# A change to a kernel

A Trainium2 kernel in raw Bass. Each change is traced through the code before it is run; then its result is given, and at the end why.

## The inputs

From the reference program:

~~~python
D_MODEL = 1024
BATCH = 1
SEQ = 512
DEPTH = 1
CHUNK = 64
Q_BLOCK = 128
NORM_EPS = 1e-6
MLA_HEADS = 8
MLA_Q_RANK = 384
MLA_KV_RANK = 256
MLA_NOPE = 64
MLA_ROPE = 32
MLA_QK_DIM = MLA_NOPE + MLA_ROPE
MLA_V = 64
ROPE_THETA = 10000.0
FOX_HEADS = 8
FOX_HEAD_DIM = 64
FOX_WIDTH = FOX_HEADS * FOX_HEAD_DIM
SSM_HEADS = 16
SSM_HEAD_DIM = 64
SSM_INNER = SSM_HEADS * SSM_HEAD_DIM
SSM_GROUPS = 2
SSM_STATE = 128
SSM_CONV = 4
SSM_XBC = SSM_INNER + 2 * SSM_GROUPS * SSM_STATE
D_FF = 2816
FFN_CONV = 3
N_BRANCH = 3
MLA_OUT = MLA_HEADS * MLA_V
MLA_IN = MLA_Q_RANK + MLA_KV_RANK + MLA_ROPE
FOX_IN = 3 * FOX_WIDTH + FOX_HEADS
SSM_IN = SSM_INNER + SSM_XBC + SSM_HEADS
GATE_IN = N_BRANCH * D_MODEL
D_IN = MLA_IN + FOX_IN + SSM_IN + GATE_IN
PLE_DIM = 256
BRANCH_WIDTH = D_MODEL // 2
N_BRANCH_2 = 4
SG_BLOCK = 128
SG_GROUPS = 4
SG_WIDTH = BRANCH_WIDTH
GLA_HEADS = 4
GLA_DK = 64
GLA_DV = BRANCH_WIDTH // GLA_HEADS
GLA_RANK = 16
GLA_TAU = 16.0
ATT_HEADS = 8
ATT_BAND = 9
def setup_inputs(seed=0):
    out = dict(first_inputs(seed))
    for name, value in second_inputs(seed + 1).items():
        if name != "x":
            out[name + "_2"] = value
    return out
def setup_inputs(seed=0):
    import zlib
    import numpy as np
    out = dict(_drawn_inputs(seed))
    spreads = {}
    factors = {'norm_mix_g': 3.041,
     'b_gate': 8.0,
     'mla_q_norm_g': 8.0,
     'mla_kv_norm_g': 8.0,
     'mla_q_gain': 8.0,
     'mla_k_gain': 8.0,
     'fox_q_gain': 8.0,
     'fox_k_gain': 8.0,
     'ssm_conv_b': 22.78,
     'ssm_D': 180.979,
     'ssm_norm_g': 20.242,
     'norm_ffn_g': 3.566,
     'ffn_conv_b': 7.219,
     'sg_ln_g_2': 42.073,
     'sg_ln_b_2': 172.765,
     'gla_b_a_2': 5.881,
     'gla_norm_g_2': 37.459,
     'conv_dw_b_2': 19.132,
     'conv_ln_g_2': 145.233,
     'conv_ln_b_2': 200.0,
     'b_gate_2': 29.6,
     'norm3_g_2': 200.0,
     'b_ple_gate_2': 200.0,
     'norm1_g_2': 2.783,
     'sg_b_2': 29.363,
     'gla_w_a2_2': 3.502,
     'att_rel_bias_2': 24.466,
     'norm2_g_2': 8.0,
     'p_2': 8.0,
     'w_ple_gate_2': 8.0,
     'w_ple_2': 8.0}
    for name, (base, spread) in spreads.items():
        noise = np.random.default_rng([zlib.crc32(name.encode()), seed]).standard_normal(out[name].shape)
        drawn = base * np.exp(spread * noise) if base else spread * noise
        out[name] = __import__('jax').numpy.asarray(drawn.astype(out[name].dtype))
    for name, factor in factors.items():
        out[name] = (out[name] * factor).astype(out[name].dtype)
    return out
~~~

## The kernel

This version passes the check below. Parts that the changes do not touch are left out, as marked.

~~~python
from contextlib import ExitStack
import numpy as np
import concourse.bass as bass
from concourse import mybir
F32 = mybir.dt.float32
F32R = mybir.dt.float32r
I32 = mybir.dt.int32
ALU = mybir.AluOpType
ACT = mybir.ActivationFunctionType
AX = mybir.AxisListType.X
P = 128
EPS = 1e-6
# ... lines 13 to 19 stand in the diff
    KT = DM // P
    ROPE = 32
    NOPE = 64
    DQ = NOPE + ROPE
    HEADS = 8
    HD = 64
    SH = A["ssm_D"].shape[1]
    QR = A["mla_w_uq"].shape[1]
    KVR = A["mla_w_ukv"].shape[1]
    DFF = A["ffn_w_down"].shape[1]
    FT = DFF // P
    FA = FT // 2 + 1
    RING = 3
    SLAB = 256 * KT
    NB = 8
# ... lines 35 to 42 left out
    first, second = ([(n, *x) for x in branch_order(4)] for n in range(2))
# ... lines 44 to 50 left out
    with ExitStack() as ctx:
        def sb(name, shape, dt=F32):
            return ctx.enter_context(nc.sbuf_tensor(name, shape, dt))
        def sem(name):
            return ctx.enter_context(nc.semaphore(name))
        with ExitStack() as again:
            spare_r = again.enter_context(nc.sbuf_tensor("spare_r", [P, NT * DM], F32R))
        X = sb("X", [P, NT, DM])
# ... lines 59 to 69 left out
        WH = sb("WH", [P, RING, SLAB], F32R)
        with ExitStack() as again:
            WL = again.enter_context(nc.sbuf_tensor("WL", [P, RING, SLAB], F32R))
# ... lines 73 to 78 stand in the diff
        ident = sb("ident", [P, P])
        ones = sb("ones", [P, P])
        with ExitStack() as again:
# ... lines 82 to 84 left out
        stat = sb("stat", [P, 64])
# ... lines 86 to 99 left out
        ps = [ctx.enter_context(nc.psum_tensor(f"ps{i}", [P, 512], F32)) for i in range(NB)]
        def split_at(off, *shape):
            return at(off, *shape, area=arena_r)
# ... lines 103 to 119 left out
        def gate_tile(tag, i, c):
            if tag == "G2" and i == 0:
                return at(18432, 4, S)[:, c, :]
            G = gate_places(tag)[0]
# ... lines 124 to 128 left out
        def plain(ap):
            return ap.bitcast(F32)
        def at(off, *shape, area=None):
            n = int(np.prod(shape))
            v = (arena if area is None else area)[:, off:off + n]
            if len(shape) == 1:
                return v
            names = "abcd"[:len(shape)]
            return v.rearrange(f"p ({' '.join(names)}) -> p {' '.join(names)}",
                               **{c: s for c, s in zip(names, shape)})
        def bc(ap, shape):
            return ap.to_broadcast(shape)
        pe_done = sem("pe_done")
        bank_free = [sem(f"bank_free{b}") for b in range(NB)]
        slab_in = [sem(f"slab_in{b}") for b in range(RING)]
        slab_hi = sem("slab_hi")
        slab_lo = sem("slab_lo")
        slab_piece = sem("slab_piece")
        hi_ready = sem("hi_ready")
# ... lines 148 to 160 left out
        ple_in = sem("ple_in")
# ... lines 162 to 174 left out
        xn_ready = sem("xn_ready")
# ... lines 176 to 201 left out
        prod_ready = sem("prod_ready")
# ... lines 203 to 206 left out
        h_ready = sem("h_ready")
# ... lines 208 to 232 left out
        xw_ready = sem("xw_ready")
# ... lines 234 to 239 stand in the diff
        def param(name, ap, n):
            start = place[-1][1] + place[-1][2] if place else 0
            if start // P != (start + n - 1) // P:
# ... lines 243 to 248 stand in the diff
            n = (s // 2 % NT + 1) * P
# ... lines 250 to 300 left out
        HOME, DONE = {}, {}
        slabs = []
        release = []
        stage_slabs = []
        stage_done = []
        XN, JUNK = 16384, 20480
# ... lines 307 to 314 left out
        slab_of = {}
        def use(eng, name):
            eng.wait_ge(pe_done, DONE[name])
            return ps[HOME[name][0]]
        def freed(ins, name):
            ins.then_inc(bank_free[HOME[name][0]], 1)
# ... lines 321 to 330 stand in the diff
        @block.tensor
        def _(pe):
            parts = [0]
            def bank(name, counted=True, pinned=None, hold=False):
                if pinned is None:
                    pinned = ring.pop(0)
                    if not hold:
                        ring.append(pinned)
                HOME[name] = (pinned, uses[pinned])
                if counted:
                    DONE[name] = len(DONE) + 1
                slab_of[name] = len(slabs) - 1
                if uses[pinned]:
                    pe.wait_ge(bank_free[pinned], uses[pinned])
                uses[pinned] += 1
                return ps[pinned]
            ring, uses = list(range(NB)), [0] * NB
            def slab(kt, cols, *pieces):
                i = len(slabs)
# ... lines 350 to 362 stand in the diff
                    for k in range(kt):
                        sl = slice(c0 + c * P, c0 + (c + 1) * P)
                        mm = product(b[:, :], [x[:, k, sl] for x in w], src(k), k == 0, k == kt - 1)
                    mm.then_inc(pe_done, 1)
                    if between is not None and c == tiles // 2 - 1:
                        between()
            def gemm_t(name, w, kt, c0, n, src, half=0):
                for t in range(NT):
                    b = bank((name, t, half))
                    for k in range(kt):
                        mm = product(b[:, 0:n], src(k, t), [x[:, k, c0:c0 + n] for x in w], k == 0, k == kt - 1)
# ... lines 374 to 419 left out
            def gemm_f_by_halves(name, w, tiles, between=None):
                banks = [bank((name, c), counted=False) for c in range(tiles)]
                for half in range(2):
# ... lines 423 to 426 left out
                    cols = slice(half * S // 2, (half + 1) * S // 2)
                    for k in range(KT):
                        normed(k, half)
                        for c in range(tiles):
                            mm = product(banks[c][:, cols], [x[:, k, c * P:(c + 1) * P] for x in w],
                                         [HH[:, k, cols], HL[:, k, cols]], k == 0, k == KT - 1)
                            if half == 1 and k == KT - 1:
                                mm.then_inc(pe_done, 1)
# ... lines 435 to 442 stand in the diff
            def norm_half(half):
                tag, n, _ = norm_now
                pe.wait_ge(xn_ready, NT * n + 2 * half + 2)
                for i in range(KT // 2):
                    b = bank((tag, half, i))
# ... lines 448 to 454 stand in the diff
                    tag, j, pair, t = step_of(tags, step)
# ... lines 456 to 614 left out
            def pe_ssm():
# ... lines 616 to 624 left out
                SS, EB = at(19456, S), at(25088, NT, P)
# ... lines 626 to 746 left out
            def pe_wout(tag, name, need, off):
                mg = pair(off, KT)
                full = A[name][0].rearrange("(k p) n -> p k n", p=P)
                asked = [0]
                def src(k, t):
                    if asked[0] <= k:
                        pe.wait_ge(merged_ready, need - KT + k + 1)
                        asked[0] = k + 1
                    return [m[:, k, t * P:(t + 1) * P] for m in mg]
                for half in range(2):
                    gemm_t_long(tag, full, 512 * half, src, half)
            def pe_down(tag, name, k0, kn, need):
                full = A[name][0].rearrange("(k p) n -> p k n", p=P)
                ht = pair(0, kn)
                asked = [0]
                def src(k, t):
                    if asked[0] <= k:
                        pe.wait_ge(h_ready, need - kn + k + 1)
                        asked[0] = k + 1
                    return [h[:, k, t * P:(t + 1) * P] for h in ht]
                for half in range(2):
                    gemm_t_long(tag, full, 512 * half, src, half, k0, kn)
# ... lines 769 to 903 left out
            def pe_convin():
                for j in range(2):
                    for name, c in (("cg", 4624), ("ca", 4112)):
# ... lines 907 to 909 left out
                        else:
                            gemm_f(name, w, KT, 0, 2, hn, 2 * j)
                        slab_read()
            def column_sums(name, src, nth):
# ... lines 914 to 927 stand in the diff
                def beside(t):
                    if t == 1:
                        norm_half(1)
                    if t == 3:
                        pe.wait_ge(ple_in, 16)
# ... lines 933 to 949 left out
                for t in range(NT):
                    b = bank(("pg", t, 1))
                    for k in range(KT):
                        if t == 0 and k == 4:
                            ws.append(slab(4, 512, full[:, 4:8, 512:1024]))
                        mm = product(b[:, :], hnt(k, t), [x[:, k % 4, :] for x in ws[k // 4]], k == 0, k == KT - 1)
                    mm.then_inc(pe_done, 1)
                slab_read()
            program = {
                "init": lambda: (pe_init(), norm("n1", 0)), "mla": pe_mla,
                "ssm": pe_ssm, "gates1": pe_gates1,
                "wout1": lambda: (pe_wout("wo1", "w_out", 8, 8192), norm("n2", 1)), "ffn1a": lambda: pe_ffn1(0, FA),
# ... lines 962 to 970 stand in the diff
                stage_slabs.append(len(slabs) - 1)
                stage_done.append(len(DONE))
        @block.sync
        def _(sp):
            def parameters():
                sp.wait_ge(rows_zero, 1)
# ... lines 977 to 983 left out
                sp.dma_start(kgr[:, :], A["mla_k_gain"][0, NOPE:DQ].partition_broadcast(P)).then_inc(small_in, 16)
                sp.dma_start(drow[:, :], A["ssm_D"][0].partition_broadcast(P)).then_inc(small_in, 16)
                sp.dma_start(hb[32:32 + HEADS, 0:1], A["fox_b_f"].rearrange("l h -> h l"), allow_slow_non_contiguous=True).then_inc(small_in, 16)
                sp.dma_start(hb[96:96 + SH, 1:2], A["ssm_dt_bias"].rearrange("l h -> h l"), allow_slow_non_contiguous=True).then_inc(small_in, 16)
                sp.dma_start(hb[0:SH, 2:3], A["ssm_A_log"].rearrange("l h -> h l"), allow_slow_non_contiguous=True).then_inc(small_in, 16)
# ... lines 989 to 995 stand in the diff
                        sp.dma_start(X[:, t, :], xr[:, t, :]).then_inc(x_in[t], 16)
                    for ap, start, n in first_params[1:]:
                        sp.dma_start(rows[start % P:start % P + n, start // P, 0:ap.shape[1]], ap)\
# ... lines 999 to 1003 left out
                dst = W[:, i % RING, 0:kt * cols].rearrange("p (k n) -> p k n", k=kt)
# ... lines 1005 to 1121 left out
        def _(act):
            chain = [0]
            roots = [0]
            made = [0]
            def split(upto):
# ... lines 1127 to 1135 stand in the diff
                sl = slice(q * n, q * n + n)
                act.wait_ge(slab_in[j % RING], 16 * loaded(j))
                ins = act.activation(WH[:, j % RING, sl], W[:, j % RING, sl], ACT.Copy)
# ... lines 1139 to 1143 left out
            def result(name):
                split(slab_of[name] + 1)
                return use(act, name)
# ... lines 1147 to 1154 left out
            def act_init():
                xr = A["x"][0].rearrange("(t p) d -> p t d", p=P)
# ... lines 1157 to 1168 stand in the diff
                        b = use(act, (f"n{n + 1}", half, k // 2))
                        act.activation(HH[:, k, cols], b[:, k % 2 * 256:k % 2 * 256 + 256], ACT.Copy,
                                       scale=pcol(gain, k)).then_inc(hi_ready, 1)
                if tag is None:
# ... lines 1173 to 1182 left out
                    for t in range(2, NT):
                        act.wait_ge(x_in[t], 16)
                        square(t, n)
# ... lines 1186 to 1199 stand in the diff
                for now in range(steps + LAG):
# ... lines 1201 to 1426 left out
            def act_only_splits(tag):
                for half in range(2):
                    split(slab_of[tag, 0, half] + 1)
# ... lines 1430 to 1436 left out
                def high(i):
                    act.wait_ge(prod_ready, i + 1)
                    act.activation(hh[:, i - i0, :], p[:, i % 2, :], ACT.Copy).then_inc(hi_ready, 1)
# ... lines 1440 to 1545 left out
            def act_convin():
                G = at(8192, 4, S)
# ... lines 1548 to 1551 left out
            def act_conv_squares():
                y, sq = at(CONV, 4, S), at(18432, 4, S)
                for c in range(4):
                    act.wait_ge(conv_centred, c + 1)
                    act.activation(sq[:, c, :], y[:, c, :], ACT.Square).then_inc(conv_squared, 1)
            def act_conv_out():
                y = at(CONV, 4, S)
                for c in range(4):
# ... lines 1560 to 1582 stand in the diff
                wp = slab_of["pp", 0, 0]
                split(wp)
                for k in range(2):
                    b = use(act, ("pT", k))
                    act.activation(pt[:, k, :], b[:, :], ACT.Copy).then_inc(hi_ready, 1)
# ... lines 1588 to 1614 left out
            program = {
# ... lines 1616 to 1618 left out
                "ffn1a": lambda: act_ffn1(0, FA),
                "down1a": lambda: act_only_splits("dn1a"), "ffn1b": lambda: act_ffn1(FA, FT),
# ... lines 1621 to 1629 stand in the diff
                    program[s]()
# ... lines 1631 to 1633 left out
        def _(dve):
            chain = [0]
            roots = [0]
            made = [0]
            highs = [0]
            def split(upto):
                while made[0] < min(upto + 1, len(slabs)):
# ... lines 1641 to 1649 stand in the diff
                n = slabs[j][0] * slabs[j][1] // 4
                sl = slice(q * n, q * n + n)
# ... lines 1652 to 1661 left out
            def result(name):
                split(slab_of[name] + 1)
                return use(dve, name)
            def copied(name):
                split(slab_of[name] + 1)
                taken(dve, name)
            def high():
                highs[0] += 1
                dve.wait_ge(hi_ready, highs[0])
# ... lines 1671 to 1725 left out
            def scaled(t, nth, dst):
                dve.wait_ge(norm_root, NT * NORMS[nth] + t + 1)
                link(dve.reciprocal(stat[:, t:t + 1], stat[:, t:t + 1]))
                return dve.tensor_scalar(dst, X[:, t, :], stat[:, t:t + 1], None, ALU.mult)
            def dve_norm(n, gain, tag=None):
                def lows(half, k0=0, k1=KT):
                    cols = slice(half * S // 2, (half + 1) * S // 2)
                    for k in range(k0, k1):
# ... lines 1734 to 1741 left out
                            ins.then_inc(norm_low, 1)
# ... lines 1743 to 1749 stand in the diff
                    b = use(dve, "gain")
# ... lines 1751 to 1761 left out
                    lows(1)
# ... lines 1763 to 1779 stand in the diff
                def least(step):
                    tag, j, pair, t = step_of(tags, step)
                    n = (t + 1) * P
                    for s in (2 * j, 2 * j + 1):
# ... lines 1784 to 1787 left out
                        freed(dve.tensor_tensor_reduce(out=weights(p, s), in0=b[:, 0:n],
                                                       in1=mask(tag, 2 * pair + s % 2)[:, S - n:S],
                                                       scale=1.0, scalar=3.0e38, op0=ALU.add, op1=ALU.min,
                                                       accum_out=rowneg[:, s:s + 1]), (tag, "S", s))
# ... lines 1792 to 1809 left out
                    src = backwards(b[:, :]) if tag == "band" else in_tiles(b[:, :])
# ... lines 1811 to 1913 left out
                freed(dve.tensor_scalar(Ka[:, :, :, HD + 1], f, -1.0, None, ALU.mult), "FT")
# ... lines 1915 to 1952 left out
            def dve_ssm():
                raw, acc = at(20480, 2, 516), at(21512, 3, S)
                xt, Bt = at(12288, NT, DM), at(18432, NT, 256)
                SS, EB = at(19456, S), at(25088, NT, P)
# ... lines 1957 to 2021 left out
                M, U = at(23552, 3, 4, P), split_at(25088, S)
# ... lines 2023 to 2165 left out
            def add(tag, t, half):
                b = result((tag, t, half))
                sl = slice(half * 512, (half + 1) * 512)
                freed(dve.tensor_tensor(X[:, t, sl], X[:, t, sl], b[:, :], ALU.add), (tag, t, half))
            def dve_add(tag):
                for half in range(2):
                    for t in range(NT):
                        add(tag, t, half)
# ... lines 2174 to 2372 left out
            def dve_conv_norm():
# ... lines 2374 to 2376 left out
                dve.wait_ge(conv_root_ready, 1)
# ... lines 2378 to 2397 stand in the diff
                th, tl = split_at(0, 2, S), split_at(2 * S, 2, S)
# ... lines 2399 to 2407 left out
                def added(t, half):
                    sl = slice(half * 512, half * 512 + 512)
                    dve.tensor_tensor(X[:, t, sl], X[:, t, sl], g[:, half, t, :], ALU.add).then_inc(ple_added, 1)
# ... lines 2411 to 2427 left out
                for t in range(NT):
# ... lines 2429 to 2437 left out
                    dve.tensor_scalar(X[:, t, :], xf[:, t, :], stat2[:, t:t + 1], None, ALU.mult).then_inc(x_ready, 1)
            program = {
                "init": lambda: (dve_init(), dve_norm(0, "mix_g")), "mla": dve_mla,
                "ssm": dve_ssm, "gates1": dve_gates1, "wout1": lambda: dve_norm(1, "ffn_g", "wo1"),
                "ffn1a": lambda: dve_ffn1(0, FA),
# ... lines 2443 to 2451 stand in the diff
                    program[s]()
                split(stage_slabs[k] + 2)
# ... lines 2454 to 2472 left out
~~~

## The check

Each version is built for the chip and then run in the instruction-level simulator with its race detector on. The run must end, and the outputs must be finite and agree with the reference within bounds. A version can fail by a data race, a semaphore race, a deadlock, NaN or inf, wrong values, a read of memory that it has not written, or a refusal by the build. The simulator fills memory that was never written with NaN and refuses most reads of bytes that still belong to an earlier tile.

## Change 1, to the kernel above

~~~diff
--- before.py
+++ after.py
@@ -13,7 +13,7 @@
 NEG = -1e30
 STOP = None
 STAGES = ["init", "mla", "ssm", "gates1", "wout1", "ffn1a", "down1a", "ffn1b", "down1b",
-          "convin", "band", "sgu", "gla", "gates2", "wout2", "ff2a", "down2a", "ff2b", "down2b", "ple"]
+          "convin", "band", "sgu", "gla", "gates2", "wout2", "ffn2", "ple"]
 def build(nc, A, out):
     S, DM = A["x"].shape[1:]
     NT = S // P
@@ -73,6 +73,9 @@
         W = sb("W", [P, RING, SLAB])
         with ExitStack() as again:
             arena_r = again.enter_context(nc.sbuf_tensor("arena_r", [P, AREA], F32R))
+        with ExitStack() as again:
+            again.enter_context(nc.sbuf_tensor("before_slots", [P, 14336], F32))
+            slots_r = again.enter_context(nc.sbuf_tensor("slots_r", [P, 8192], F32R))
         arena = sb("arena", [P, AREA])
         par = sb("par", [P, 6 * P])
         rows = sb("rows", [P, 6, P])
@@ -234,6 +237,15 @@
         xd_ready = sem("xd_ready")
         ssm_rs = sem("ssm_rs")
         ple_gates_ready = sem("ple_gates_ready")
+        b11_in, b12_in, b21_in, b22_in = sem("b11_in"), sem("b12_in"), sem("b21_in"), sem("b22_in")
+        f1_in = [sem(f"f1_in{j}") for j in range(4)]
+        t1_made, t2_made, t3_made, t4_made = sem("t1_made"), sem("t2_made"), sem("t3_made"), sem("t4_made")
+        part_done = sem("part_done")
+        chain_read = sem("chain_read")
+        squared = sem("squared")
+        s1_made, s2_made, s3_made, s4_made = sem("s1_made"), sem("s2_made"), sem("s3_made"), sem("s4_made")
+        form_hi = sem("form_hi")
+        a_forms, b_forms, c_forms = sem("a_forms"), sem("b_forms"), sem("c_forms")
         rel_dram = nc.dram_tensor("rel_dram", [HEADS, 640], F32, kind="Internal").ap()
         col = {}
         place = []
@@ -243,6 +255,11 @@
                 start = (start // P + 1) * P
             place.append((ap, start, n))
             col[name] = start
+        def win(c0, c1, name="w_in"):
+            return A[name][0, :, c0:c1].rearrange("(k p) n -> p k n", p=P)
+        def xn_at(n, t):
+            off = XN + t * DM if n not in XN_OF else XN_OF[n][t // 2] + t % 2 * DM
+            return at(off, DM)
         def turned(s):
             return s - s % 2 if s // 2 % NT < 2 else s
         def weights(p, s):
@@ -321,10 +338,42 @@
         def taken(eng, name):
             eng.wait_ge(bank_free[HOME[name][0]], HOME[name][1] + 1)
         def loaded(i):
-            return sum(len(slabs[j][2]) for j in range(i % RING, i + 1, RING))
+            return sum(len(slabs[j][2]) for j in range(i % RING, i + 1, RING) if j not in raw_of)
         def scan_slab(i):
             n, kind, cc, j = SCAN_GATES[i][0]
             return slab_of[("G1", kind, n, cc), 2 * j if kind == "g" else 0]
+        CHUNKS, PAIRS, FORMS = 4, 4, 7
+        PARTS = [("P1", 0, "A", "b11", 0, 0), ("P5", 3, "C", "t1", 2, 1), ("P2", 1, "B", "b21", 0, 0),
+                 ("P6", 4, "A", "t2", 0, 1), ("P3", 6, "C", "b22", 0, 1), ("P7", 5, "A", "t3", 2, 1),
+                 ("P4", 2, "A", "t4", 2, 0)]
+        PART_BANKS = {"A": 0, "B": 2, "C": 4}
+        FORM_HI, FORM_LO, RAW_SLOTS, RELU, SQ = 0, 7168, 14336, 22528, 23552
+        XN_OF = {4: (RAW_SLOTS, RAW_SLOTS + 4096)}
+        raw_of, f2_slabs = {}, []
+        def raw_slot(name):
+            if name < RING:
+                return W[:, name, :], WL[:, name, :]
+            off = RAW_SLOTS + 2048 * (name - RING)
+            return at(off, 2048), slots_r[:, off - RAW_SLOTS:off - RAW_SLOTS + 2048]
+        def chunk_slots(c):
+            w = [(f2_slabs[0] + j) % RING for j in range(RING)]
+            if c == 0:
+                return dict(s=(w[0], w[1], w[2], w[0]), b11=3, b12=4, b22=5, b21=6, t3=w[1], t2=w[2], t4=w[0])
+            o = chunk_slots(c - 1)
+            n = dict(s=(o["b11"], o["b12"], o["b21"], o["b11"]), b11=o["b22"], b12=o["t3"], b22=o["t4"], b21=o["t2"],
+                     t3=o["b12"], t2=o["b21"], t4=o["b11"])
+            if c == CHUNKS - 1:
+                n.update(s=(*n["s"][:3], n["s"][1]), t2=n["s"][0], t3=n["s"][2], t4=n["s"][1])
+            return n
+        def slab_before(c, what):
+            slot = chunk_slots(c)[what]
+            j = max(j for j in range(4) if chunk_slots(c)["s"][j] == slot)
+            return release[f2_slabs[11 * c + j]]
+        def part_end(c, name, t=1):
+            return part_done, 14 * c + 2 * [p[0] for p in PARTS].index(name) + t + 1
+        def form(i, first, n, area):
+            off = (FORM_HI if area == "hi" else FORM_LO) + (i % PAIRS) * FORMS * 256 + first * 256
+            return at(off, 256 * n, area=arena_r)
         NORMS = {0: 0, 1: 1, 2: 2, 3: 3, 4: 4, "final": 5}
         SSQ = {0: 0, "ssm": 4, 1: 8, 2: 12, 3: 16, 4: 20, "final": 24}
         block = ctx.enter_context(nc.Block())
@@ -350,13 +399,14 @@
                 slabs.append((kt, cols, pieces))
                 release.append(None)
                 pe.wait_ge(slab_lo, i + 1)
-                return [w[:, i % RING, 0:kt * cols].rearrange("p (k n) -> p k n", k=kt) for w in (WH, WL)]
+                low = WL[:, i % RING, :] if i not in raw_of else raw_slot(raw_of[i])[1]
+                return [w[:, 0:kt * cols].rearrange("p (k n) -> p k n", k=kt) for w in (WH[:, i % RING, :], low)]
             def slab_read():
                 release[-1] = (pe_done, len(DONE))
-            def product(out_, st, mv, first, last):
-                pe.matmul(out_, st[0], mv[0], start=first, stop=False)
-                pe.matmul(out_, st[0], mv[1], start=False, stop=False)
-                return pe.matmul(out_, st[1], mv[0], start=False, stop=last)
+            def product(out_, st, mv, first, last, chained=False):
+                pe.matmul(out_, st[0], mv[0], start=first, stop=False, skip_group_check=chained)
+                pe.matmul(out_, st[0], mv[1], start=False, stop=False, skip_group_check=chained)
+                return pe.matmul(out_, st[1], mv[0], start=False, stop=last, skip_group_check=chained)
             def gemm_f(name, w, kt, c0, tiles, src, n0=0, between=None):
                 for c in range(tiles):
                     b = bank((name, n0 + c))
@@ -435,8 +485,6 @@
                                 DONE[name, c] = len(DONE) + 1
             def pair(off, tiles):
                 return split_at(off, tiles, S), split_at(off + tiles * S, tiles, S)
-            def win(c0, c1, name="w_in"):
-                return A[name][0, :, c0:c1].rearrange("(k p) n -> p k n", p=P)
             def norm(tag, n):
                 norm_now[:] = [tag, n, [0, 0]]
                 norm_half(0)
@@ -448,7 +496,7 @@
                     for k in (2 * i, 2 * i + 1):
                         for t in range(2):
                             tr = pe.transpose(b[:, (k % 2) * 2 * P + t * P:(k % 2) * 2 * P + (t + 1) * P],
-                                              at(XN, NT, DM)[:, 2 * half + t, k * P:(k + 1) * P], ident[:, :])
+                                              xn_at(n, 2 * half + t)[:, k * P:(k + 1) * P], ident[:, :])
                     tr.then_inc(pe_done, 1)
             def scores_by(tags, lhs, rhs, ready):
                 def scores(step):
@@ -914,14 +962,43 @@
                 b = bank(name)
                 pe.wait_ge(conv_added, nth)
                 pe.matmul(b[:, :], ones[:, :], src, start=True, stop=True).then_inc(pe_done, 1)
-            def pe_ff2(i0, i1):
-                for i in range(i0, i1):
-                    w = slab(KT, 256, win(i * 256, i * 256 + 256, "w_ff1_2"))
-                    if i == 0:
-                        gemm_f_by_halves(("f1", i), w, 2)
-                    else:
-                        gemm_f(("f1", i), w, KT, 0, 2, hn)
-                    slab_read()
+            def pe_ffn2():
+                for c in range(CHUNKS):
+                    for j in range(4):
+                        i, n = 4 * c + j, len(slabs)
+                        f2_slabs.append(n)
+                        if c > 0:
+                            raw_of[n] = chunk_slots(c)["s"][j]
+                        w = slab(KT, 256, win(i * 256, i * 256 + 256, "w_ff1_2"))
+                        if i == 0:
+                            gemm_f_by_halves(("f1", i), w, 2)
+                            ring[:] = [6, 7]
+                        else:
+                            gemm_f(("f1", i), w, KT, 0, 2, hn)
+                        slab_read()
+                    part_products(c)
+                ring[:] = list(range(NB))
+            def part_products(c):
+                for m, (name, f, group, source, t0, cols) in enumerate(PARTS):
+                    n = len(slabs)
+                    f2_slabs.append(n)
+                    raw_of[n] = chunk_slots(c)["b12" if source == "t1" else source]
+                    w = slab(PAIRS, 512)
+                    for t in range(2):
+                        if name in ("P1", "P5", "P2"):
+                            b = bank(("dn2", c, group, t), counted=False, pinned=PART_BANKS[group] + t)
+                        else:
+                            pe.wait_ge(chain_read, 8 * c + {"P6": 0, "P3": 2, "P7": 4, "P4": 6}[name] + t + 1)
+                        b = ps[PART_BANKS[group] + t]
+                        for k in range(PAIRS):
+                            if t == 0:
+                                forms = a_forms if f == 0 else b_forms if f <= 3 else c_forms
+                                pe.wait_ge(forms, PAIRS * c + k + 1)
+                            st = [form(k, f, 1, h)[:, t * P:(t + 1) * P] for h in ("hi", "lo")]
+                            mm = product(b[:, :], st, [x[:, k, :] for x in w],
+                                         k == 0 and name in ("P1", "P5", "P2"), k == PAIRS - 1, True)
+                        mm.then_inc(part_done, 1)
+                    release[-1] = part_end(c, name)
             def pe_ple():
                 pt, pin = pair(0, 2), at(24576, NT, 256)
                 full = A["w_ple_gate_2"][0].rearrange("(k p) n -> p k n", p=P)
@@ -962,9 +1039,7 @@
                 "down1a": lambda: pe_down("dn1a", "ffn_w_down", 0, FA, FA), "ffn1b": lambda: pe_ffn1(FA, FT),
                 "down1b": lambda: (pe_down("dn1b", "ffn_w_down", FA, FT - FA, FT), norm("n3", 2)),
                 "convin": pe_convin, "band": pe_band, "sgu": pe_sgu, "gla": pe_gla, "gates2": pe_gates2,
-                "wout2": lambda: (pe_wout("wo2", "w_out_2", 16, 0), norm("n4", 3)), "ff2a": lambda: pe_ff2(0, 8),
-                "down2a": lambda: pe_down("dn2a", "w_ff2_2", 0, 16, FT + 16), "ff2b": lambda: pe_ff2(8, 16),
-                "down2b": lambda: (pe_down("dn2b", "w_ff2_2", 16, 16, FT + 32), norm("n5", 4)), "ple": pe_ple,
+                "wout2": lambda: (pe_wout("wo2", "w_out_2", 16, 0), norm("n4", 3)), "ffn2": lambda: (pe_ffn2(), norm("n5", 4)), "ple": pe_ple,
             }
             for s in stages:
                 program[s]()
@@ -989,7 +1064,46 @@
             sp.wait_ge(rows_zero, 1)
             ap, start, n = first_params[0]
             sp.dma_start(rows[start:start + n, 0, 0:ap.shape[1]], ap).then_inc(gain_in, 16)
+            full2 = A["w_ff2_2"][0].rearrange("(k p) n -> p k n", p=P)
+            def second_weights(c, name, loaded_sem):
+                kh, nh = int(name[1]) - 1, int(name[2]) - 1
+                dst = raw_slot(chunk_slots(c)[name])[0].rearrange("p (k n) -> p k n", k=PAIRS)
+                sp.dma_start(dst, full2[:, 8 * c + kh:8 * c + 8:2, nh * 512:nh * 512 + 512]).then_inc(loaded_sem, 16)
+            def first_weights(c, j):
+                i = 4 * c + j
+                dst = raw_slot(chunk_slots(c)["s"][j])[0].rearrange("p (k n) -> p k n", k=KT)
+                sp.dma_start(dst, win(i * 256, i * 256 + 256, "w_ff1_2")).then_inc(f1_in[j], 16)
+            def chunk_weights(c):
+                if c == 0:
+                    sp.wait_ge(pe_done, DONE["n4", 1, KT // 2 - 1])
+                    second_weights(0, "b11", b11_in)
+                    second_weights(0, "b12", b12_in)
+                    second_weights(0, "b22", b22_in)
+                    second_weights(0, "b21", b21_in)
+                    return
+                sp.wait_ge(*part_end(c - 1, "P1"))
+                first_weights(c, 0)
+                sp.wait_ge(*part_end(c - 1, "P5"))
+                first_weights(c, 1)
+                sp.wait_ge(*part_end(c - 1, "P2"))
+                first_weights(c, 2)
+                sp.wait_ge(*part_end(c - 1, "P6"))
+                second_weights(c, "b21", b21_in)
+                sp.wait_ge(*part_end(c - 1, "P3"))
+                second_weights(c, "b11", b11_in)
+                sp.wait_ge(*part_end(c - 1, "P7"))
+                second_weights(c, "b12", b12_in)
+                sp.wait_ge(*part_end(c - 1, "P4"))
+                second_weights(c, "b22", b22_in)
+                sp.wait_ge(*release[f2_slabs[11 * c + (1 if c == CHUNKS - 1 else 0)]])
+                first_weights(c, 3)
             for i, (kt, cols, pieces) in enumerate(slabs):
+                if i in f2_slabs[3:]:
+                    c, j = divmod(f2_slabs.index(i), 11)
+                    if j == 0 or (c, j) == (0, 4):
+                        chunk_weights(c)
+                    if (c, j) != (0, 3):
+                        continue
                 if i == 1:
                     xr = A["x"][0].rearrange("(t p) d -> p t d", p=P)
                     for t in range(2, NT):
@@ -1127,9 +1241,24 @@
                 while made[0] < min(upto + 1, len(slabs)):
                     j = made[0]
                     n = slabs[j][0] * slabs[j][1]
-                    act.wait_ge(slab_in[j % RING], 16 * loaded(j))
-                    act.activation(WH[:, j % RING, 0:n], W[:, j % RING, 0:n], ACT.Copy).then_inc(slab_hi, 1)
+                    src = W[:, j % RING, :]
+                    if j in raw_of:
+                        c, what = divmod(f2_slabs.index(j), 11)
+                        act.wait_ge(*release[j - RING])
+                        src = raw_slot(raw_of[j])[0]
+                        if what < 4:
+                            act.wait_ge(f1_in[what], 16 * c)
+                        else:
+                            arrived(c, PARTS[what - 4][3])
+                    else:
+                        act.wait_ge(slab_in[j % RING], 16 * loaded(j))
+                    act.activation(WH[:, j % RING, 0:n], src[:, 0:n], ACT.Copy).then_inc(slab_hi, 1)
                     made[0] += 1
+            def arrived(c, source):
+                if source[0] == "b":
+                    act.wait_ge({"b11": b11_in, "b21": b21_in, "b22": b22_in}[source], 16 * (c + 1))
+                else:
+                    act.wait_ge({"t1": t1_made, "t2": t2_made, "t3": t3_made, "t4": t4_made}[source], c + 1)
             def split_piece(j, q):
                 assert made[0] == j
                 n = slabs[j][0] * slabs[j][1] // 4
@@ -1157,12 +1286,18 @@
                 for t in range(2):
                     act.dma_start(X[:, t, :], xr[:, t, :]).then_inc(x_in[t], 16)
             def square(t, nth):
-                act.activation(at(JUNK, NT, DM)[:, t, :], X[:, t, :], ACT.Square, accum_out=stat[:, t:t + 1])\
+                junk = at(JUNK, NT, DM)[:, t, :] if nth != 4 else at(RELU + t % 3 * DM, DM)
+                act.activation(junk, X[:, t, :], ACT.Square, accum_out=stat[:, t:t + 1])\
                     .then_inc(ssq_ready, 1)
                 act.wait_ge(ssq_ready, SSQ[nth] + t + 1)
                 act.activation(stat[:, t:t + 1], stat[:, t:t + 1], ACT.Sqrt, bias=hb[:, 6:7], scale=1.0 / DM)\
                     .then_inc(norm_root, 1)
             def act_norm(n, gain, tag=None):
+                def added(t):
+                    if tag == "ffn2":
+                        taken(act, ("dn2", CHUNKS - 1, "C" if t < 2 else "A", t % 2))
+                    else:
+                        taken(act, (tag, t, 1))
                 def evict(half):
                     cols = slice(half * S // 2, (half + 1) * S // 2)
                     for k in range(KT):
@@ -1186,14 +1321,16 @@
                     split(1)
                     evict(1)
                     return
-                act_only_splits(tag)
+                if tag != "ffn2":
+                    act_only_splits(tag)
                 act.activation(hb[:, 7:8], ones[:, 0:1], ACT.Sqrt)
                 for t in range(NT):
                     if t == NT - 1:
                         evict(0)
-                    taken(act, (tag, t, 1))
+                    added(t)
                     square(t, n)
-                split(slab_of[tag, 0, 1] + 2)
+                if tag != "ffn2":
+                    split(slab_of[tag, 0, 1] + 2)
                 evict(1)
             def attention(tags, first, p, pts, beside_scores=None):
                 steps = len(tags) * STEPS
@@ -1560,23 +1697,41 @@
                     act.wait_ge(conv_scaled, c + 1)
                     act.activation(y[:, c, :], y[:, c, :], ACT.Silu, scale=pcol("cl_g", c),
                                    bias=pcol("cl_b", c)).then_inc(conf_out, 1)
-            def act_ff2(i0, i1):
-                r, hh = at(16384, 3, S), split_at(0, 16, S)
-                if i0 > 0:
-                    act.dma_start(at(24576, NT, 256), A["p_2"][0, 0].rearrange("(t p) d -> p t d", p=P))\
-                        .then_inc(ple_in, 16)
-                def high(n):
-                    taken(act, (("f1", n // 2), n % 2))
-                    act.activation(hh[:, n - 2 * i0, :], r[:, n % 3, :], ACT.Square).then_inc(hi_ready, 1)
-                for n in range(2 * i0, 2 * i1):
-                    b = result((("f1", n // 2), n % 2))
-                    if n >= 3:
-                        act.wait_ge(h_ready, FT + n - 2)
-                    freed(act.activation(r[:, n % 3, :], b[:, :], ACT.Relu), (("f1", n // 2), n % 2))
-                    if n > 2 * i0:
-                        high(n - 1)
-                high(2 * i1 - 1)
+            def act_ffn2():
+                r, raw = at(RELU, 2, S), at(SQ, 8, 256)
+                def relu(i, tile):
+                    b = use(act, (("f1", i), tile))
+                    if i > 0:
+                        act.wait_ge(squared, 2 * (i - 1) + tile + 1)
+                    freed(act.activation(r[:, tile, :], b[:, :], ACT.Relu), (("f1", i), tile))
+                def high(i, first, n):
+                    src = raw[:, 1 + first:1 + first + n, :].rearrange("p a b -> p (a b)")
+                    act.activation(form(i, first, n, "hi"), src, ACT.Copy).then_inc(form_hi, 1)
+                def second_tile(i, n, last):
+                    relu(i, 1)
+                    if not last:
+                        split(n + 2)
+                    act.wait_ge(s1_made, i + 1)
+                    high(i, 1, 3)
+                    if last:
+                        split(n + 2)
+                    act.wait_ge(s4_made, i + 1)
+                    high(i, 4, 3)
+                for c in range(CHUNKS):
+                    for j in range(4):
+                        i, n = 4 * c + j, f2_slabs[11 * c + j]
+                        if j > 0:
+                            second_tile(i - 1, n, False)
+                        split(n + 2)
+                        relu(i, 0)
+                        act.wait_ge(squared, 2 * i + 1)
+                        high(i, 0, 1)
+                    second_tile(4 * c + 3, f2_slabs[11 * c + 4], True)
+                    for m in range(1, 7):
+                        split(f2_slabs[11 * c + 4 + m] + 2)
             def act_ple():
+                act.dma_start(at(24576, NT, 256), A["p_2"][0, 0].rearrange("(t p) d -> p t d", p=P))\
+                    .then_inc(ple_in, 16)
                 act.dma_start(at(2048, DM), A["b_ple_gate_2"][0].partition_broadcast(P)).then_inc(load_in, 16)
                 act.dma_start(at(3072, DM), A["final_g_2"].partition_broadcast(P)).then_inc(load_in, 16)
                 pt, g, pps = split_at(0, 2, S), at(4096, 2, NT, 512), at(8192, NT, 512)
@@ -1621,9 +1776,7 @@
                 "down1b": lambda: act_norm(2, "norm1", "dn1b"), "convin": act_convin, "band": act_band, "sgu": act_sgu,
                 "gla": act_gla, "gates2": act_gates2,
                 "wout2": lambda: act_norm(3, "norm2", "wo2"),
-                "ff2a": lambda: act_ff2(0, 8),
-                "down2a": lambda: act_only_splits("dn2a"), "ff2b": lambda: act_ff2(8, 16),
-                "down2b": lambda: act_norm(4, "norm3", "dn2b"), "ple": act_ple,
+                "ffn2": lambda: (act_ffn2(), act_norm(4, "norm3", "ffn2")), "ple": act_ple,
             }
             for k, s in enumerate(stages):
                 if s in program:
@@ -1641,9 +1794,25 @@
                     j = made[0]
                     n = slabs[j][0] * slabs[j][1]
                     dve.wait_ge(slab_hi, j + 1)
-                    dve.tensor_tensor(WL[:, j % RING, 0:n], W[:, j % RING, 0:n], plain(WH[:, j % RING, 0:n]),
+                    raw, low = W[:, j % RING, :], WL[:, j % RING, :]
+                    if j in raw_of:
+                        raw, low = raw_slot(raw_of[j])
+                        c, what = divmod(f2_slabs.index(j), 11)
+                        if what >= 4:
+                            sums_of(c, PARTS[what - 4][3])
+                    dve.tensor_tensor(low[:, 0:n], raw[:, 0:n], plain(WH[:, j % RING, 0:n]),
                                       ALU.subtract).then_inc(slab_lo, 1)
                     made[0] += 1
+            def sums_of(c, source):
+                if source == "b11":
+                    dve.wait_ge(t2_made, c + 1)
+                    dve.wait_ge(t1_made, c + 1)
+                if source in ("b21", "t2"):
+                    dve.wait_ge(t4_made, c + 1)
+                if source == "b22":
+                    dve.wait_ge(t3_made, c + 1)
+                if source == "t3":
+                    dve.wait_ge(t2_made, c + 1)
             pieces = [0]
             def split_piece(j, q, high_made=False):
                 assert made[0] == j
@@ -1743,7 +1912,7 @@
                         else:
                             freed(ins, name)
                 def made(t):
-                    scaled(t, n, at(XN, NT, DM)[:, t, :]).then_inc(xn_ready, 1)
+                    scaled(t, n, xn_at(n, t)).then_inc(xn_ready, 1)
                 if tag is None:
                     made(0)
                     made(1)
@@ -1763,17 +1932,26 @@
                     return
                 if n == 1:
                     dve.wait_ge(x_again, 16)
-                for t in range(NT):
-                    add(tag, t, 0)
-                for t in range(NT):
-                    add(tag, t, 1)
-                    if 1 <= t < NT - 1:
-                        made(t - 1)
+                if tag == "ffn2":
+                    add_part = dve_ffn2()
+                    for m in (5, 6):
+                        for t in range(2):
+                            add_part(CHUNKS - 1, m, t)
+                            if m == 5:
+                                made(t)
+                else:
+                    for t in range(NT):
+                        add(tag, t, 0)
+                    for t in range(NT):
+                        add(tag, t, 1)
+                        if 1 <= t < NT - 1:
+                            made(t - 1)
                 lows(0, 0, KT // 2)
                 made(NT - 2)
                 lows(0, KT // 2, KT)
                 made(NT - 1)
-                split(slab_of[tag, 0, 1] + 2)
+                if tag != "ffn2":
+                    split(slab_of[tag, 0, 1] + 2)
                 lows(1)
             def attention(tags, first, p, pts, mask, dst, beside_scores=None):
                 steps = len(tags) * STEPS
@@ -2378,20 +2556,106 @@
                 link(dve.reciprocal(rs, rs))
                 for c in range(4):
                     dve.tensor_tensor(y[:, c, :], y[:, c, :], rs, ALU.mult).then_inc(conv_scaled, 1)
-            def dve_ff2(i0, i1):
-                r, p = at(16384, 3, S), at(17920, 2, S)
-                hh, hl = split_at(0, 16, S), split_at(16 * S, 16, S)
-                for n in range(2 * i0, 2 * i1):
-                    copied((("f1", n // 2), n % 2))
-                    if n >= 2:
-                        dve.wait_ge(h_ready, FT + n - 1)
-                    dve.tensor_tensor(p[:, n % 2, :], r[:, n % 3, :], r[:, n % 3, :], ALU.mult)\
-                        .then_inc(prod_ready, 1)
-                    dve.wait_ge(prod_ready, FT + n + 1)
-                    high()
-                    k = n - 2 * i0
-                    dve.tensor_tensor(hl[:, k, :], p[:, n % 2, :], plain(hh[:, k, :]), ALU.subtract)\
-                        .then_inc(h_ready, 1)
+            def dve_ffn2():
+                r, raw = at(RELU, 2, S), at(SQ, 8, 256)
+                def sum3(c):
+                    s = chunk_slots(c)
+                    dve.wait_ge(b22_in, 16 * (c + 1))
+                    dve.wait_ge(b12_in, 16 * (c + 1))
+                    dve.wait_ge(*slab_before(c, "t3"))
+                    dve.tensor_tensor(raw_slot(s["t3"])[0], raw_slot(s["b22"])[0], raw_slot(s["b12"])[0], ALU.subtract)\
+                        .then_inc(t3_made, 1)
+                def sum2(c):
+                    s = chunk_slots(c)
+                    dve.wait_ge(b11_in, 16 * (c + 1))
+                    dve.wait_ge(*slab_before(c, "t2"))
+                    dve.wait_ge(t3_made, c + 1)
+                    dve.tensor_tensor(raw_slot(s["t2"])[0], raw_slot(s["t3"])[0], raw_slot(s["b11"])[0], ALU.add)\
+                        .then_inc(t2_made, 1)
+                def sum1(c):
+                    s = chunk_slots(c)
+                    dve.wait_ge(t3_made, c + 1)
+                    dve.tensor_tensor(raw_slot(s["b12"])[0], raw_slot(s["b12"])[0], raw_slot(s["b11"])[0], ALU.subtract)\
+                        .then_inc(t1_made, 1)
+                def sum4(c):
+                    s = chunk_slots(c)
+                    dve.wait_ge(b21_in, 16 * (c + 1))
+                    dve.wait_ge(*slab_before(c, "t4"))
+                    dve.wait_ge(t2_made, c + 1)
+                    dve.tensor_tensor(raw_slot(s["t4"])[0], raw_slot(s["b21"])[0], raw_slot(s["t2"])[0], ALU.subtract)\
+                        .then_inc(t4_made, 1)
+                def square(i, tile):
+                    taken(dve, (("f1", i), tile))
+                    dst = raw[:, 2 * tile:2 * tile + 2, :]
+                    dst = dst[:, ::-1, :] if tile == 0 else dst
+                    v = r[:, tile, :].rearrange("p (a b) -> p a b", a=2)
+                    dve.tensor_tensor(dst, v, v, ALU.mult).then_inc(squared, 1)
+                    dve.wait_ge(squared, 2 * i + tile + 1)
+                def low(i, first, n, made_ready):
+                    highs2[0] += 1
+                    dve.wait_ge(form_hi, highs2[0])
+                    src = raw[:, 1 + first:1 + first + n, :].rearrange("p a b -> p (a b)")
+                    dve.tensor_tensor(form(i, first, n, "lo"), src, plain(form(i, first, n, "hi")), ALU.subtract)\
+                        .then_inc(made_ready, 1)
+                highs2 = [0]
+                A21, A11, A12, A22, S1, S2, S3, S4 = [raw[:, q, :] for q in range(8)]
+                def first_tile(i):
+                    square(i, 0)
+                    dve.tensor_tensor(S3, A11, A21, ALU.subtract).then_inc(s3_made, 1)
+                    low(i, 0, 1, a_forms)
+                def second_tile(i):
+                    square(i, 1)
+                    dve.tensor_tensor(S1, A21, A22, ALU.add).then_inc(s1_made, 1)
+                    dve.wait_ge(s1_made, i + 1)
+                    dve.tensor_tensor(S2, S1, A11, ALU.subtract).then_inc(s2_made, 1)
+                    dve.wait_ge(s2_made, i + 1)
+                    dve.tensor_tensor(S4, A12, S2, ALU.subtract).then_inc(s4_made, 1)
+                    dve.wait_ge(s3_made, i + 1)
+                    dve.wait_ge(s4_made, i + 1)
+                def add_part(c, m, t):
+                    name, f, group, source, t0, cols = PARTS[m]
+                    sl = slice(512 * cols, 512 * cols + 512)
+                    dve.wait_ge(*part_end(c, name, t))
+                    if name in ("P1", "P5") and c > 0:
+                        taken(dve, ("dn2", c - 1, "B", t))
+                        taken(dve, ("dn2", c - 1, "A", t))
+                    elif name not in ("P1", "P5"):
+                        dve.wait_ge(chain_read, 8 * c + {"P2": 0, "P6": 2, "P3": 4, "P7": 6, "P4": 6}[name] + t + 1
+                                    - (2 if name == "P7" else 0))
+                    b = ps[PART_BANKS[group] + t]
+                    ins = dve.tensor_tensor(X[:, t0 + t, sl], X[:, t0 + t, sl], b[:, :], ALU.add)
+                    if name in ("P2", "P3", "P4"):
+                        freed(ins, ("dn2", c, group, t))
+                    else:
+                        ins.then_inc(chain_read, 1)
+                for c in range(CHUNKS):
+                    for j in range(4):
+                        i, n = 4 * c + j, f2_slabs[11 * c + j]
+                        if j > 0:
+                            second_tile(i - 1)
+                            split(n + 2)
+                            low(i - 1, 1, 3, b_forms)
+                            low(i - 1, 4, 3, c_forms)
+                        else:
+                            split(n + 2)
+                        if j == 3:
+                            sum3(c)
+                        first_tile(i)
+                    sum2(c)
+                    sum1(c)
+                    n = f2_slabs[11 * c + 4]
+                    second_tile(4 * c + 3)
+                    low(4 * c + 3, 1, 3, b_forms)
+                    sum4(c)
+                    split(n + 2)
+                    low(4 * c + 3, 4, 3, c_forms)
+                    for m in range(7):
+                        if m > 0:
+                            split(n + m + 2)
+                        for t in range(2):
+                            if c < CHUNKS - 1 or m < 5:
+                                add_part(c, m, t)
+                return add_part
             def dve_ple():
                 bias, fg = at(2048, DM), at(3072, DM)
                 g, pps, xf = at(4096, 2, NT, 512), at(8192, NT, 512), at(XN, NT, DM)
@@ -2443,9 +2707,7 @@
                 "down1a": lambda: dve_add("dn1a"), "ffn1b": lambda: dve_ffn1(FA, FT),
                 "down1b": lambda: dve_norm(2, "norm1", "dn1b"), "convin": dve_convin, "band": dve_band, "sgu": dve_sgu,
                 "gla": dve_gla, "gates2": dve_gates2, "wout2": lambda: dve_norm(3, "norm2", "wo2"),
-                "ff2a": lambda: dve_ff2(0, 8),
-                "down2a": lambda: dve_add("dn2a"), "ff2b": lambda: dve_ff2(8, 16),
-                "down2b": lambda: dve_norm(4, "norm3", "dn2b"), "ple": dve_ple,
+                "ffn2": lambda: dve_norm(4, "norm3", "ffn2"), "ple": dve_ple,
             }
             for k, s in enumerate(stages):
                 if s in program:
~~~

### Trace

1. Hunks, in order.
   - `STAGES`: the four stages ff2a to down2b become one stage `ffn2`.
   - `slots_r`: an F32R alias of `arena[14336:22528]`, obtained by allocating `before_slots` first and freeing both before `arena`.
   - New semaphores: `b11_in` to `b22_in`, `f1_in`, `t1_made` to `t4_made`, `part_done`, `chain_read`, `squared`, `s*_made`, `form_hi`, and the three `*_forms`.
   - `win` and `xn_at` move or are added; `loaded` skips slabs in `raw_of`.
   - `PARTS`, `chunk_slots`, `slab_before`, `part_end`, `form`: a seven-product scheme over 4 chunks, 11 slabs each.
   - PE: `slab` picks its low half by slot; `product` gains `chained`; `pe_ffn2` and `part_products` use banks 0 to 5 pinned and ring `[6, 7]`.
   - SP: `chunk_weights` loads raw slots 3 to 6 and later slots.
   - ACT: `split` handles raw slabs through `arrived`; `act_ffn2`; `square` and `act_norm` changed; the `p_2` load moves to `act_ple`.
   - DVE: `split` calls `sums_of`; `dve_ffn2` with `sum1` to `sum4`, squares, lows and `add_part`; `dve_norm` changed.

2. Does the algebra hold? `dst[:, ::-1, :]` puts tokens 0-255 of feature tile 0 in raw[1] (A11) and tokens 256-511 in raw[0] (A21); tile 1 fills raw[2], raw[3]. Forms 0..6 are therefore A11, A12, A22, S1, S2, S3, S4. The code gives t3 = b22-b12, t2 = t3+b11, t1 = b12-b11, t4 = b21-t2. Bank A accumulates P1, P1+P6, +P7, +P4; bank C holds P5, then P5+P3; bank B holds P2. The targets are C11 = P1+P2, C12 = (P1+P6)+(P5+P3), C22 = P5+(P1+P6+P7), C21 = P1+P6+P7+P4. With t4 carrying the reversed sign these are the Winograd sums. The rows `8 * c + kh:8 * c + 8:2` match feature tile 8c+2k+kh. Closed.

3. Can a part overwrite a bank before it is read? `chain_read` rises 8 per chunk: P1 gives 1,2; P5 gives 3,4; P6 gives 5,6; P7 gives 7,8. PE waits 8c+t+1 before P6, 8c+3+t before P3, 8c+5+t before P7 and 8c+7+t before P4, each the read of the same bank. The banks are freed once each, on P2, P3, P4. The Trainium skill's page on PSUM forbids two engines on one bank × quadrant at once; these waits keep PE and DVE apart. Closed.

4. Do the first raw loads hit live bytes? Slots 3 to 6 cover 14336 to 22528. SP waits `DONE["n4", 1, KT // 2 - 1]`, after PE has read XN at 16384 and, through `xn_ready`, after the ACT squares into JUNK at 20480. RELU and SQ lie at 22528 to 25600, which the existing `EB` at 25088 plus 512 already reaches. Closed for the printed users.

5. Which slab does each `split` reach? The loop is `while made[0] < min(upto + 1, len(slabs))`, so slab `upto` itself is split. PE is traced before the other engines, so `len(slabs)` is the final total and does not shorten it. Let n0 = `f2_slabs[0]`. Each call of `slab` appends one entry, and each is recorded, so `f2_slabs[q]` = n0+q here: q 0 to 3 are the first-layer slabs, q 4 is P1 (b11), q 5 is P5 (t1), q 6 is P2.

6. DVE, chunk 0, by hand.
   - j=0: `split(n + 2)` reaches q 2, a normal slab. `first_tile(0)` follows.
   - j=1: `second_tile(0)`, then `split` reaches q 3, normal; SP loads it after q 0 is released. The lows follow, then `first_tile(1)`.
   - j=2: `second_tile(1)`, then `split(n0 + 4)` reaches q 4. `raw_of` holds it, `what` is 4, so `sums_of(0, "b11")` is issued.

7. Can that call be passed? Its lines are `dve.wait_ge(t2_made, c + 1)` and `dve.wait_ge(t1_made, c + 1)`, with value 1. The only increments of `t2_made` and `t1_made` stand in `sum2` and `sum1`, which DVE issues itself. They are called as `sum2(c)` and `sum1(c)` after the `for j in range(4)` loop has ended. Even `sum3(0)`, on which `sum2` waits, runs only at j=3. DVE thus waits at j=2 for instructions behind it on its own queue. The Trainium skill's SBUF/PSUM material states that the VectorE queue is strict FIFO, so nothing later can pass the wait.

8. Could q 4 already have been split before j=2, so that the loop skips it? The end of stage `wout2` calls `split(stage_slabs[k] + 2)`, where `stage_slabs` is the last slab of wout2, n0-1, so it reaches n0+1. The j=0 and j=1 calls reach n0+2 and n0+3. So `made[0]` is n0+4 on entry and the loop body runs. Could the wait be met by an old count? Both semaphores are new, and no other line increments them. The suspicion stands.

9. ACT has a matching trap. At j=3, `second_tile(2, n, False)` calls `split(n0 + 5)`, and `arrived(0, "t1")` waits `t1_made` at 1. DVE cannot reach `sum1` without first passing its own `split(n + 2)` at j=3, which waits `slab_hi` for q 5. Removing only the first wait would leave this cycle between ACT and DVE.

10. Do the other engines save it? ACT gets past q 4 (`release` of q 1, then `b11_in`) and goes on to relu(1,1), after which it waits `s1_made` at 2. DVE issued that in `second_tile(1)`, before the stuck split. ACT then does the high halves of slab 1 and relu(2,0), and waits `squared` at 5, which DVE never gives. PE finishes at most the slabs already split and stops at `slab_lo` for q 4. SP cannot pass `part_end(0, "P1")`. All of them stop.

11. Is something met earlier on the path? Before j=2 the accesses include the squares, forms and lows of slab 0 and of the first tile of slab 1. `square(1, 0)` overwrites A21 and A11 after `low(0, 0, 1)` waited `form_hi`, and after S1 and S2 of slab 0 were waited through `s1_made` and `s4_made`. S1 to S4 are rewritten only after the lows waited the matching highs. ACT rewrites RELU only after `squared`. Form pairs 0 and 1 lie apart. The reversed destination step stays inside dim 1 of the free axis and is an ordinary element step. No earlier race appears. The F32R in-place low write, `low` over `raw` in slots 3 to 6, has identical extents and is not reached.

12. Weighing: steps 6 to 8 give a wait on DVE for its own later instruction, in chunk 0, on every schedule; step 9 gives a second cycle behind it. The products and banks are right, but they are not reached. The expectation is that the run stops in `ffn2` at the third first-layer slab with DVE waiting on `t2_made`.

Verdict before the run: it deadlocks (chance of passing: 3 in 100).

### Result

The version deadlocked.

~~~text
DeadlockException: Deadlock detected!
simulate(): machine quiescent with 41 timeline(s) still parked — deadlock:
  core 0 I-10978: parked on SemWait { wait: SyncWait { sync_type: semaphore, id: 220, ant_name: Some("part_done"), wait_mode: sem_ge_imm, wait_value: Some(2), wait_reg: None }, receive_overhead_ns: 0 }
  core 0 I-11337: parked on SemWait { wait: SyncWait { sync_type: semaphore, id: 100, ant_name: Some("pe_done"), wait_mode: sem_ge_imm, wait_value: Some(643), wait_reg: None }, receive_overhead_ns: 8 }
  core 0 I-13155: parked on SemWait { wait: SyncWait { sync_type: semaphore, id: 222, ant_name: Some("squared"), wait_mode: sem_ge_imm, wait_value: Some(5), wait_reg: None }, receive_overhead_ns: 8 }
  core 0 I-16644: parked on SemWait { wait: SyncWait { sync_type: semaphore, id: 217, ant_name: Some("t2_made"), wait_mode: sem_ge_imm, wait_value: Some(1), wait_reg: None }, receive_overhead_ns: 11 }
  core 0 I-8811: parked on SemWait { wait: SyncWait { sync_type: semaphore, id: 108, ant_name: Some("bank_free7"), wait_mode: sem_ge_imm, wait_value: Some(66), wait_reg: None }, receive_overhead_ns: 29 }
[cut]
~~~

## Trying a fix

Steps 6 to 9 find this: `t2_made` at 1 is DVE's wait and `squared` at 5 is ACT's; the printed message is cut. A repair must keep both loops from splitting slabs past q 3 before the sums, whose targets need slabs already released.

~~~diff
--- before.py
+++ after.py
@@ -1720,5 +1720,5 @@
                 for c in range(CHUNKS):
                     for j in range(4):
-                        i, n = 4 * c + j, f2_slabs[11 * c + j]
+                        i, n = 4 * c + j, f2_slabs[11 * c + min(j, 1)]
                         if j > 0:
                             second_tile(i - 1, n, False)
@@ -2631,5 +2631,5 @@
                 for c in range(CHUNKS):
                     for j in range(4):
-                        i, n = 4 * c + j, f2_slabs[11 * c + j]
+                        i, n = 4 * c + j, f2_slabs[11 * c + min(j, 1)]
                         if j > 0:
                             second_tile(i - 1)
~~~

In the loops `n + 2` now reaches q 2 at j=0 and q 3 afterwards. DVE issues all four sums before its split to q 6, and ACT writes the highs that DVE needs before it waits `t1_made`. The later part splits keep their order and reach every slab. The slot rotation and bank waits recount without a cycle. The risk is a race or a wrong value in the parts, which have never run, or in left-out code. Chance of passing: 77 in 100.

The patched version passed the check.

The run confirms that the sums are now issued before the split that waits for them; the patched version was not run on a chip. The first try's `squared` at 5 stands in step 10, not in "Steps 6 to 9". The patch cures the order without a new wait. It gives up ACT's early split of q 4, which needed no sum, so "must keep both loops" was too strict for that split. No run tested either hunk alone.

## Why change 1 failed

A wait on a strict FIFO queue can be met only by an earlier instruction of that queue or by another engine. Before the change each split waited for loads and other engines' halves that needed nothing behind it on its own queue, so running two slabs ahead was safe. A chip would hang too: the code's wait precedes its only producer on one queue, and the Trainium skill's page Debugging Trainium Hangs lists unsatisfiable waits as a cause.

The trace in hindsight. The forecast before the first run was right, and by the right cause; steps 6 to 8 decided it.
Step 10 is false twice. PE "stops at `slab_lo` for q 4": it is parked at `bank_free7` 66, likely because n0+3's second tile needs the bank that `relu(2, 1)` would free. And ACT "gets past q 4 ... and goes on to relu(1,1)": `second_tile(1)` does `relu(1, 1)` first, then splits q 4.
The second cycle of step 9 follows from the code but was not run alone; the patched version removes both. Step 4 rested partly on left-out lines. The weight sums and products of step 2 and the bank waits of step 3 were first reached by the patched version, which passed in the simulator.

To carry over. When a split-ahead loop gains waits for sums, list the highest slab each call reaches, for each engine that splits. Check that every sum it waits for is issued earlier on that queue, or by another engine that can reach the sum without anything that this queue issues after the wait.
